# A change to a kernel

A Trainium2 kernel in Tile for eight cores. Each change is traced through the code before it is run; then its result is given, and at the end why.

## The inputs

From the reference program:

~~~python
D_MODEL = 1024
BATCH = 1
SEQ = 2048
DEPTH = 2
HEAD_DIM = 64
ATTN_WIDTH = D_MODEL
N_Q_HEADS = ATTN_WIDTH // HEAD_DIM
N_KV_HEADS = N_Q_HEADS // 4
Q_PER_KV = N_Q_HEADS // N_KV_HEADS
KV_WIDTH = N_KV_HEADS * HEAD_DIM
WINDOW = 128
ATTN_BLOCK = 128
D_INNER = D_MODEL
SSM_HEAD_DIM = 64
N_SSM_HEADS = D_INNER // SSM_HEAD_DIM
N_SSM_GROUPS = 2
SSM_HEADS_PER_GROUP = N_SSM_HEADS // N_SSM_GROUPS
D_STATE = 128
CONV_WIDTH = 4
CHUNK = 128
CONV_CH = D_INNER + 2 * N_SSM_GROUPS * D_STATE
MIX_WIDTH = ATTN_WIDTH + D_INNER
IN_SPLITS = tuple(int(s) for s in np.cumsum([ATTN_WIDTH, KV_WIDTH, KV_WIDTH, ATTN_WIDTH, D_INNER, CONV_CH]))
IN_WIDTH = IN_SPLITS[-1] + N_SSM_HEADS
DEEPNORM_ALPHA = (2.0 * DEPTH) ** 0.25
DEEPNORM_BETA = (8.0 * DEPTH) ** -0.25
LN_EPS = 1e-5
RMS_EPS = 1e-5
kernel_name = "hybrid_swa_sink_ssd_deepnorm"
_drawn_inputs = setup_float32
def setup_float32(seed: int = 0) -> dict:
    key = jax.random.key(0)
    ks = jax.random.split(key, 12)
    f32 = jnp.float32
    x = jax.random.normal(ks[0], (BATCH, SEQ, D_MODEL), f32)
    w_in = jax.random.normal(ks[1], (DEPTH, D_MODEL, IN_WIDTH), f32) * D_MODEL ** -0.5
    conv_w = jax.random.normal(ks[2], (DEPTH, CONV_WIDTH, CONV_CH), f32) * CONV_WIDTH ** -0.5
    conv_b = jax.random.normal(ks[3], (DEPTH, CONV_CH), f32) * 0.02
    dt0 = jnp.exp(jax.random.uniform(ks[4], (DEPTH, N_SSM_HEADS), f32) * (jnp.log(0.1) - jnp.log(0.001)) + jnp.log(0.001))
    dt_bias = dt0 + jnp.log(-jnp.expm1(-dt0))
    a_log = jnp.log(jax.random.uniform(ks[5], (DEPTH, N_SSM_HEADS), f32, 1.0, 16.0))
    d_skip = 1.0 + 0.1 * jax.random.normal(ks[6], (DEPTH, N_SSM_HEADS), f32)
    ssm_norm_w = 1.0 + 0.02 * jax.random.normal(ks[7], (DEPTH, D_INNER), f32)
    sinks = jax.random.normal(ks[8], (DEPTH, N_Q_HEADS), f32)
    w_out = jax.random.normal(ks[9], (DEPTH, MIX_WIDTH, D_MODEL), f32) * (MIX_WIDTH ** -0.5 * DEEPNORM_BETA)
    ln_g = 1.0 + 0.02 * jax.random.normal(ks[10], (DEPTH, D_MODEL), f32)
    ln_b = 0.02 * jax.random.normal(ks[11], (DEPTH, D_MODEL), f32)
    return {"x": x, "w_in": w_in, "conv_w": conv_w, "conv_b": conv_b, "dt_bias": dt_bias,
            "a_log": a_log, "d_skip": d_skip, "ssm_norm_w": ssm_norm_w, "sinks": sinks,
            "w_out": w_out, "ln_g": ln_g, "ln_b": ln_b}
def setup_float32(seed=0):
    import zlib
    import numpy as np
    out = dict(_drawn_inputs(seed))
    spreads = {}
    factors = {'conv_b': 5.864, 'ssm_norm_w': 8.0, 'sinks': 67.087}
    for name, (base, spread) in spreads.items():
        noise = np.random.default_rng([zlib.crc32(name.encode()), seed]).standard_normal(out[name].shape)
        drawn = base * np.exp(spread * noise) if base else spread * noise
        out[name] = __import__('jax').numpy.asarray(drawn.astype(out[name].dtype))
    for name, factor in factors.items():
        out[name] = (out[name] * factor).astype(out[name].dtype)
    return out
def setup_inputs():
    return {k: jnp.asarray(v).astype(jnp.bfloat16) for k, v in setup_float32(0).items()}
~~~

## The kernel

This version passes the check below. Parts that the changes do not touch are left out, as marked.

~~~python
import numpy as np
import ml_dtypes
import concourse.bass as bass
import concourse.tile as tile
from concourse import mybir
from concourse.libnrt import PhysicalAddress, get_dma_mask_from_physical, logical_to_physical_core_id
F32 = mybir.dt.float32
BF16 = mybir.dt.bfloat16
U8 = mybir.dt.uint8
ALU = mybir.AluOpType
ACTF = mybir.ActivationFunctionType
AX = mybir.AxisListType
GROUPS = [list(range(8))]
ALPHA = (2.0 * 2) ** 0.25
NBUF = 8
MANUAL = {mybir.EngineType.PE, mybir.EngineType.DVE}
def input_shard_spec():
    return {}
def _constants():
    p = np.arange(128)
    bf = ml_dtypes.bfloat16
    r, c = p[:, None], p[None, :]
    le = (r <= c).astype(np.float32)
    gt = (r > c).astype(np.float32)
    cbf = np.zeros((128, 512), bf)
    cbf[:, 0:128] = np.eye(128).astype(bf)
    cbf[:, 128:256] = le.astype(bf)
    cbf[:, 256:384] = gt.astype(bf)
    mask = np.broadcast_to((c <= r)[:, None, :], (128, 2, 128)).astype(np.uint8).reshape(128, 256)
    cbf[:, 384:512] = np.ascontiguousarray(mask).view(bf)
    cf = np.concatenate([((r - c) % 128).astype(np.float32), le, gt, np.ones((128, 128), np.float32)], 1)
    core = np.zeros((8, 128, 8), np.float32)
    for k in range(8):
        core[k, :, 0] = 0.0 if k == 0 else 1.0
        core[k, :, 4] = 1.0e30 if k == 0 else 0.0
        for t in range(3):
            if k > 0:
                core[k, 3 * (k - 1) + t, 1 + t] = 1.0
    return {"cbf": cbf, "cf": cf, "core": core}
def kernel(tc, ins, outs):
    nc = tc.nc
    V, S, G, T, SY = nc.vector, nc.scalar, nc.gpsimd, nc.tensor, nc.sync
    cons = {k: nc.inline_tensor(v, name="c_" + k) for k, v in _constants().items()}
    x, w_in, w_out = ins["x"], ins["w_in"], ins["w_out"]
    out = outs[0]
    from contextlib import ExitStack
    with ExitStack() as st:
        cp = st.enter_context(tc.sbuf_pool(name="const", bufs=1))
        wp = st.enter_context(tc.sbuf_pool(name="wts", bufs=NBUF))
        lp = st.enter_context(tc.sbuf_pool(name="layer", bufs=1))
# ... lines 51 to 53 left out
        ptp = st.enter_context(tc.psum_pool(name="ptp", bufs=2))
        pid_s = SY.partition_id()
        pid_g = G.partition_id()
        def mm_tile():
            return pmm.tile([128, 512], F32, name="mm", tag="mm")
        def s_tile(i):
            return psS.tile([128, 512], F32, name=f"S{i % 2}", tag=f"S{i % 2}")
        def tp_tile():
            return ptp.tile([128, 1024], BF16, name="tp", tag="tp")
        xtok = [lp.tile([128, 1024], BF16, name=f"xtok{b}", tag=f"xtok{b}") for b in range(2)]
        cbf = cp.tile([128, 512], BF16, name="cbf")
        S.dma_start(out=cbf[:], in_=cons["cbf"][:, :])
        cf = cp.tile([128, 512], F32, name="cf")
        dist = cf[:, 0:128]
        ident, le_b, gt_b = cbf[:, 0:128], cbf[:, 128:256], cbf[:, 256:384]
        mask_u8 = cbf[:, 384:512].bitcast(U8).rearrange("p (a t) -> p a t", a=2)
        WCH = []
        orders = ((1024, 0, 512, 4608, 3584, 4096, 2560, 3072, 1536, 2048),
                  (1024, 2560, 3072, 0, 512, 4608, 3584, 4096, 1536, 2048))
        for l in range(2):
            WCH += [(l, c) for c in orders[l]] + [(l, -1 - r) for r in range(4)]
        wtile = {}
        wnext = [0]
        def load_next(parts=1, after=None, early=0, between=None, columns=False):
            i = wnext[0]
            if i >= len(WCH):
                return
            wnext[0] += 1
            l, c0 = WCH[i]
            if c0 >= 0:
                t = wp.tile([128, 8, 512], BF16, name="w", tag="w")
                src = w_in[l, :, c0:c0 + 512].rearrange("(k p) c -> p k c", p=128)
                if after is not None:
                    G.tensor_copy(t[0:1, 0, 0:1], after)
                if columns:
                    for q in range(2):
                        cs = slice(q * 256, (q + 1) * 256)
                        SY.dma_start(out=t[:, :, cs], in_=src[:, :, cs])
                    parts = 0
                n = 8 // max(parts, 1)
                for q in range(parts):
                    if between is not None and q == 1:
                        between()
                    (S if q < early else SY).dma_start(out=t[:, q * n:(q + 1) * n, :], in_=src[:, q * n:(q + 1) * n, :])
            else:
                r0 = (-1 - c0) * 512
                t = wp.tile([128, 4, 1024], BF16, name="w", tag="w")
                SY.dma_start(out=t[:], in_=w_out[l, r0:r0 + 512, :].rearrange("(c p) m -> p c m", p=128))
            wtile[(l, c0)] = t
        load_x = lambda: [SY.dma_start(out=xtok[b][:], in_=x[0, bass.ds(pid_s * 256 + 128 * b, 128), :])
                          for b in range(2)]
        load_next(4, early=1, between=load_x)
        halo24 = lp.tile([3, 1024], BF16, name="halo3", tag="halo0")
        SY.dma_start(out=halo24[:], in_=x[0, bass.ds((pid_s * 256 + 2045) % 2048, 3), :])
        core = cp.tile([128, 8], F32, name="core")
        SY.dma_start(out=core[:], in_=cons["core"][bass.ds(pid_s, 1), :, :].rearrange("o p t -> (o p) t"))
        load_next(columns=True)
        SY.dma_start(out=cf[:], in_=cons["cf"][:, :])
        vrA = cp.tile([120, 128], BF16, name="vrA")
        G.dma_start(out=vrA[96:120, :], in_=ins["conv_b"].rearrange("l (c p) -> (l c) p", p=128))
        G.dma_start(out=vrA[0:96, :], in_=ins["conv_w"].rearrange("l k (c p) -> (l k c) p", p=128))
        wdt2 = cp.tile([128, 2, 8, 16], BF16, name="wdt2")
        SY.dma_start(out=wdt2[:, 0], in_=w_in[0, :, 5120:5136].rearrange("(k p) c -> p k c", p=128))
        b4 = cp.tile([128, 4, 32], BF16, name="b4")
        for i, nm in enumerate(("dt_bias", "a_log", "d_skip", "sinks")):
            G.dma_start(out=b4[:, i, :], in_=ins[nm].rearrange("l h -> (l h)").partition_broadcast(128))
        for _ in range(2):
            load_next()
        vrB = cp.tile([16, 128], BF16, name="vrB")
        G.dma_start(out=vrB[0:8, :], in_=ins["ln_g"][0].rearrange("(c p) -> c p", p=128))
        G.dma_start(out=vrB[8:16, :], in_=ins["ln_b"][0].rearrange("(c p) -> c p", p=128))
        def build_diag(l):
            d = lp.tile([128, 48, 128], BF16, name="diag", tag="diag")
            for t0, t1 in ((8, 12), (0, 8)):
                for k in range(4):
                    G.affine_select(out=d[:, k * 12 + t0:k * 12 + t1, :],
                                    in_=cwb[:, l * 48 + k * 12 + t0:l * 48 + k * 12 + t1].unsqueeze(2)
                                    .to_broadcast([128, t1 - t0, 128]),
                                    compare_op=ALU.is_equal, fill=0.0, base=0, pattern=[[0, t1 - t0], [-1, 128]],
                                    channel_multiplier=1)
            return d
        def open_exchange(l):
            kvall = lp.tile([128, 8, 512], BF16, name="kvall", tag="kvall")
            stin = lp.tile([128, 8, 132], BF16, name="stin", tag="stin")
            prev = lp.tile([128, 8, 128], BF16, name="prev", tag="prev")
            outs_ = [kvall, stin, prev]
            if l == 0:
                outs_.append(lp.tile([24, 1024], BF16, name="halo_n", tag="halo1"))
            cm = tc.collective(replica_groups=GROUPS, shared_outs=[t[:] for t in outs_], sems=len(outs_))
            return cm, cm.__enter__(), outs_
        def exchange(cc, i, dst, src, **how):
            inc = cc.remote_dma_broadcast_einops(dst[:], src, remote_sem=cc.sems[i], **how)
            cc.wait_inc(cc.sems[i], inc, acquire=[dst[:]])
# ... lines 147 to 160 left out
        def v_project(l, xT, vsb, hm, b):
            wkv = wtile[(l, 1024)]
            ps = mm_tile()
            for k in range(8):
                T.matmul(ps[:, 0:256], lhsT=xT[:, k, 4 + 128 * b:132 + 128 * b],
                         rhs=wkv[:, k, 256:512], start=k == 0, stop=k == 7)
            S.copy(vsb[:, b, :], ps[:, 0:256])
            if b == 1:
                S.copy(hm[:, 256:512], ps[:, 0:256])
        def k_project(l, xT, kT, kTs, hm, t0=0, t1=256):
# ... lines 171 to 185 left out
            def v_step(b, k):
                T.matmul(pv[b][:, 0:256], lhsT=xT[:, k, 4 + 128 * b:132 + 128 * b],
                         rhs=wkv[:, k, 256:512], start=k == 0, stop=k == 7)
# ... lines 189 to 207 left out
        def zs_project(l, xT, gzs, b, n, k0=0, k1=8):
            wz = wtile[(l, 2560 + 512 * n)]
            if k0 == 0:
                zps[n] = s_tile(n)
            ps = zps[n]
            for k in range(k0, k1):
                T.matmul(ps[:], lhsT=xT[:, k, 4 + 128 * b:132 + 128 * b], rhs=wz[:, k, :],
                         start=k == 0, stop=k == 7)
            if k1 < 8:
                return
            th = sp.tile([128, 512], BF16, name="th5", tag="b1", bufs=4)
            S.activation(th[:], ps[:], ACTF.Tanh, scale=0.5)
            V.scalar_tensor_tensor(gzs[:, b, n * 512:(n + 1) * 512], th[:], 1.0, ps[:], ALU.add, ALU.mult)
        region = st.enter_context(tc.manual_schedule(engines=MANUAL))
        idle = lp.tile([128, 512], BF16, name="idle", tag="qT0")
        V.memset(idle[:], 0.0)
        def warm_up(n):
            ps = mm_tile()
            for _ in range(n):
                T.matmul(ps[:], lhsT=idle[:, 0:128], rhs=idle[:], start=True, stop=True)
        ones = cp.tile([1, 256], BF16, name="ones")
        V.memset(ones[:], 1.0)
        warm = cp.tile([1, 8], F32, name="warm")
        S.activation(warm[:], ones[:, 0:8], ACTF.Exp)
        xT = lp.tile([128, 8, 260], BF16, name="xT", tag="xT")
        warm_up(8)
        for b in range(2):
            for i, copy in enumerate((V.tensor_copy, S.copy)):
                tp = tp_tile() if i == 0 else psS.tile([128, 1024], BF16, name="tpS", tag=f"S{b}")
                for k in range(4):
                    T.transpose(tp[:, k * 128:(k + 1) * 128], xtok[b][:, (4 * i + k) * 128:(4 * i + k + 1) * 128], ident)
                copy(xT[:, 4 * i:4 * i + 4, 4 + 128 * b:132 + 128 * b],
                     tp[:, 0:512].rearrange("p (k t) -> p k t", k=4))
        cm, cc, ex_outs = open_exchange(0)
        for l in range(2):
            last = l == 1
            def bcd(nm, tag):
                t = lp.tile([128, 1024], BF16, name=tag, tag=tag)
                G.dma_start(out=t[:], in_=ins[nm][l].partition_broadcast(128))
                return t
            def bch(ap):
                return ap.unsqueeze(2).to_broadcast([128, 16, 64])
            def bc8(ap):
                return ap.unsqueeze(2).to_broadcast([128, 8, 64])
            def bc2(ap):
                return ap.unsqueeze(1).to_broadcast([128, 2, 16])
            kT = lp.tile([128, 2, 256], BF16, name="kT", tag="kT")
            kTs = lp.tile([128, 2, 256], BF16, name="kTs", tag="kTs")
            vsb = lp.tile([128, 2, 256], BF16, name="vsb", tag="vsb")
            hm = lp.tile([128, 512], BF16, name="hm", tag="hm")
            gzs = lp.tile([128, 2, 1024], BF16, name="gzs", tag="gzs")
            if l == 0:
                kv_project(l, xT, kT, kTs, vsb, hm)
            else:
                v_project(l, xT, vsb, hm, 0)
                zs_project(l, xT, gzs, 0, 0)
                k_project(l, xT, kT, kTs, hm, 0, 128)
                ln_T_prev(1)
                zs_project(l, xT, gzs, 0, 1)
                k_project(l, xT, kT, kTs, hm, 128, 256)
                v_project(l, xT, vsb, hm, 1)
            if l == 1:
                load_next()
            if l == 0:
                tp = tp_tile()
                T.transpose(tp[:, :120], vrA[:], ident[:120, :120])
                cwb = cp.tile([128, 96], BF16, name="cwb")
                V.tensor_scalar(cwb[:], tp[:, :96], 0.5, None, ALU.mult)
                cbb = cp.tile([128, 24], F32, name="cbb")
                V.tensor_scalar(cbb[:], tp[:, 96:120], 0.5, None, ALU.mult)
                distB = cp.tile([128, 128], F32, name="distB")
                V.scalar_tensor_tensor(distB[:], cf[:, 128:256], core[:, 4:5], dist, ALU.mult, ALU.add)
                V.copy_predicated(distB[:], mask_u8[:, 0, :], dist)
                sel = cp.tile([24, 3], BF16, name="sel")
                V.tensor_copy(sel[:], core[0:24, 1:4])
                flag = core[:, 0:1]
                sel3 = cp.tile([3, 3], BF16, name="sel3")
                V.tensor_scalar(sel3[:], ident[0:3, 0:3], core[0:3, 0:1], None, ALU.mult)
                bf = cp.tile([128, 4, 2, 16], F32, name="bf")
                V.tensor_copy(bf[:].rearrange("p a l h -> p (a l h)"), b4[:].rearrange("p a h -> p (a h)"))
                ae = cp.tile([128, 2, 16], F32, name="ae")
                S.activation(ae[:], bf[:, 1], ACTF.Exp)
                V.tensor_scalar(ae[:], ae[:], -1.0, None, ALU.mult)
                nsink = cp.tile([128, 2, 16], F32, name="nsink")
                V.tensor_scalar(nsink[:], bf[:, 3], -1.0, None, ALU.mult)
                dcol = cp.tile([128, 2, 8], F32, name="dcol")
                for a in range(2):
                    V.tensor_copy(dcol[64 * a:64 * a + 64], bf[64 * a:64 * a + 64, 2].rearrange(
                        "p l (k a) -> p l k a", a=2)[:, :, :, a])
                neghalf = cp.tile([128, 2], F32, name="neghalf")
                V.memset(neghalf[:], -0.5)
                eps = cp.tile([128, 1], F32, name="eps")
                V.memset(eps[:], 1.0e-5)
                alibi = [cp.tile([128, 8, 128], F32, name=f"alibi{kp}") for kp in range(2)]
                def set_alibi(eng, kp, d):
                    for h in range(8):
                        eng.tensor_scalar(alibi[kp][:, h, :], d, float(2.0 ** (-8.0 * (8 * kp + h + 1) / 16)), None,
                                          ALU.mult)
                G.dma_start(out=wdt2[:, 1], in_=w_in[1, :, 5120:5136].rearrange("(k p) c -> p k c", p=128))
            if l == 1:
                cm, cc, ex_outs = open_exchange(l)
            kvall, stin, prev = ex_outs[:3]
            exchange(cc, 0, kvall, hm[:], repeat="R p f -> S p R f")
            if l == 0:
                for _ in range(NBUF - 3):
                    load_next(1, hm[0:1, 0:1])
            diag = build_diag(l)
            diagD = lp.tile([128, 8, 128], BF16, name="diagD", tag="diagD")
            G.affine_select(out=diagD[:], in_=dcol[:, l, :].unsqueeze(2).to_broadcast([128, 8, 128]),
                            compare_op=ALU.is_equal, fill=0.0, base=0, pattern=[[0, 8], [-1, 128]],
                            channel_multiplier=1)
            wdt = wdt2[:, l]
            dt = lp.tile([128, 2, 16], F32, name="dt", tag="dt")
            dA = lp.tile([128, 2, 16], F32, name="dA", tag="dA")
            dAb = lp.tile([128, 2, 16], BF16, name="dAb", tag="dAb")
            def softplus():
                pd = mm_tile()
                for b in range(2):
                    for k in range(8):
                        T.matmul(pd[:, b * 16:b * 16 + 16], lhsT=xT[:, k, 4 + 128 * b:132 + 128 * b], rhs=wdt[:, k, :],
                                 start=k == 0, stop=k == 7)
                u = sp.tile([128, 2, 16], F32, name="u", bufs=1)
                V.tensor_tensor(u[:], pd[:, 0:32].rearrange("p (b h) -> p b h", b=2), bc2(bf[:, 0, l, :]), ALU.add)
                e1 = sp.tile([128, 2, 16], F32, name="e1", bufs=1)
                V.scalar_tensor_tensor(e1[:], u[:], -1.0, u[:], ALU.mult, ALU.min)
                S.activation(e1[:], e1[:], ACTF.Exp)
                S.activation(e1[:], e1[:], ACTF.Ln, bias=1.0)
                S.activation(warm[:], e1[0:1, 0, 0:8], ACTF.Exp)
                return u, e1
            def softplus_end(u, e1):
                V.scalar_tensor_tensor(dt[:], u[:], 0.0, e1[:], ALU.max, ALU.add)
                V.tensor_tensor(dA[:], dt[:], bc2(ae[:, l, :]), ALU.mult)
                V.tensor_copy(dAb[:], dA[:])
            ex = lp.tile([128, 3, 2, 16], F32, name="ex", tag="ex")
            ecs, dte, cdec = ex[:, 0], ex[:, 1], ex[:, 2]
            dd0 = lp.tile([128, 16], F32, name="dd0", tag="dd0")
            def cumsums():
                pc = mm_tile()
                for i in range(3):
                    T.matmul(pc[:, i * 32:(i + 1) * 32], lhsT=cf[:, 128 + i * 128:256 + i * 128],
                             rhs=dA[:].rearrange("p b h -> p (b h)"), start=True, stop=True)
                S.activation(ex[:].rearrange("p a b h -> p (a b h)"), pc[:, 0:96], ACTF.Exp)
                V.tensor_tensor(dd0[:], dte[:, 0, :], cdec[:, 1, :], ALU.mult)
            def halo_cols():
                ph = mm_tile()
                for k in range(8):
                    T.matmul(ph[:, k * 3:(k + 1) * 3], lhsT=halo24[:, k * 128:(k + 1) * 128], rhs=sel[:] if l > 0 else sel3[:],
                             start=True, stop=True)
                if l == 0:
                    V.tensor_copy(xT[:, :, 1:4], ph[:, 0:24].rearrange("p (k t) -> p k t", k=8))
                else:
                    fb = sp.tile([128, 8], F32, name="fb", bufs=1)
                    V.tensor_scalar(fb[:], lnc[:, 8:16], flag, None, ALU.mult)
                    for k in range(8):
                        V.tensor_scalar(xT[:, k, 1:4], ph[:, k * 3:(k + 1) * 3], lnc[:, k:k + 1],
                                        fb[:, k:k + 1], ALU.mult, ALU.add)
            xsT = lp.tile([128, 8, 256], BF16, name="xsT", tag="xsT")
            bcT = lp.tile([128, 4, 256], BF16, name="bcT", tag="bcT")
            xrs = {}
            def xproj(c):
                wx = wtile[(l, 3584 + 512 * (c // 4))]
                ps = s_tile(0) if c == 7 else mm_tile()
                o = (c % 4) * 128
                for k in range(8):
                    T.matmul(ps[:, :259], lhsT=wx[:, k, o:o + 128], rhs=xT[:, k, 1:260],
                             start=k == 0, stop=k == 7)
                xr = sp.tile([128, 260], BF16, name="xr", bufs=3)
                S.copy(xr[:, 0:259], ps[:, :259])
                xrs[c] = xr
                if c % 4 == 3:
                    load_next()
            def xconv(c):
                xr = xrs.pop(c)
# ... lines 381 to 385 left out
                th = sp.tile([128, 256], BF16, name="th", bufs=3)
                S.activation(th[:], pcv[:, :256], ACTF.Tanh, bias=bias)
                hb = sp.tile([128, 256], BF16, name="hb", bufs=2)
                S.activation(hb[:], pcv[:, :256], ACTF.Identity, bias=bias)
                dst = xsT[:, c, :] if c < 8 else bcT[:, c - 8, :]
                if c in (8, 9, 10, 11, 0, 1, 2, 3, 4, 5):
                    hu = sp.tile([128, 256], F32, name="hu", bufs=2)
                    G.tensor_tensor(hu[:], th[:], hb[:], ALU.mult)
                    G.tensor_tensor(dst, hu[:], hb[:], ALU.add)
                else:
                    V.scalar_tensor_tensor(dst, th[:], 1.0, hb[:], ALU.add, ALU.mult)
            qTs = [lp.tile([128, 4, 256], BF16, name=f"qT{kp}", tag=f"qT{kp}") for kp in range(2)]
            def q_tile(kp, g):
                wq = wtile[(l, 512 * kp)]
                ps = mm_tile()
                for k in range(8):
                    T.matmul(ps[:, :256], lhsT=wq[:, k, g * 128:(g + 1) * 128],
                             rhs=xT[:, k, 4:260], start=k == 0, stop=k == 7)
                S.activation(qTs[kp][:, g, :], ps[:, :256], ACTF.Copy, scale=-0.125)
                if g == 3 and (l == 1 or kp == 1):
                    if l == 0:
                        load_next(1, qTs[1][0:1, 3, 0:1])
                    load_next()
            kvh = lp.tile([128, 768], BF16, name="kvh", tag="kvh")
            def halo_kv():
                G.tensor_copy(kvh[:, 256:768],
                              kvall[:].rearrange("p r f -> p (r f)")[:, bass.ds(((pid_g + 7) % 8) * 512, 512)])
                G.tensor_copy(kvh[64:128, 0:256], kvh[0:64, 256:512])
                G.tensor_copy(kvh[0:64, 0:256], kvh[64:128, 256:512])
            acc = {}
            def att_a(kp, b, gp):
                kv = 2 * kp + gp
                qT = qTs[kp]
                if gp == 0:
                    acc[kp, b] = (sp.tile([128, 8], F32, name="mx"), sp.tile([128, 8], F32, name="sm"))
                mx, sm = acc[kp, b]
                pe = sp.tile([128, 4, 128], F32, name="pe", tag="f2", bufs=2)
                P = sp.tile([128, 4, 128], BF16, name="P")
                Ss = [psS.tile([128, 2, 256], F32, name=f"S{s}", tag=f"S{s}") for s in range(2)]
                for gi in range(2):
                    for s in range(2):
                        pr = slice(64 * s, 64 * s + 64)
                        ks = kT if s == gp else kTs
                        lq = qT[pr, 2 * gp + gi, b * 128:(b + 1) * 128]
                        if b == 1:
                            T.matmul(Ss[s][:, gi, :], lhsT=lq, rhs=ks[pr, kp, 0:256], start=True, stop=True)
                        else:
                            kh = 256 if s == gp else 0
                            T.matmul(Ss[s][:, gi, 0:128], lhsT=lq, rhs=kvh[pr, kh + kp * 128:kh + (kp + 1) * 128],
                                     start=True, stop=True)
                    if b == 0:
                        for s in range(2):
                            pr = slice(64 * s, 64 * s + 64)
                            ks = kT if s == gp else kTs
                            lq = qT[pr, 2 * gp + gi, b * 128:(b + 1) * 128]
                            T.matmul(Ss[s][:, gi, 128:256], lhsT=lq, rhs=ks[pr, kp, 0:128],
                                     start=True, stop=True)
                for s in range(2):
                    V.copy_predicated(Ss[s][:, :, 0:128], mask_u8, Ss[s][:, :, 128:256])
                    for gi in range(2):
                        h = 4 * kv + 2 * gi + s
                        i, j = 2 * s + gi, 4 * gp + 2 * gi + s
                        V.tensor_tensor_reduce(pe[:, i, :], Ss[s][:, gi, 0:128], alibi[kp][:, h - 8 * kp, :],
                                               op0=ALU.add, op1=ALU.min, scale=1.0,
                                               scalar=nsink[:, l, h:h + 1], accum_out=mx[:, j:j + 1])
                        S.activation(P[:, i, :], pe[:, i, :], ACTF.Exp, bias=mx[:, j:j + 1], scale=-1.0,
                                     accum_out=sm[:, j:j + 1])
                acc[kp, b, gp] = P
                if gp == 1:
                    es = sp.tile([128, 8], F32, name="es")
                    V.tensor_tensor(es[:], bf[:, 3, l, 8 * kp:8 * kp + 8], mx[:], ALU.add)
                    S.activation(es[:], es[:], ACTF.Exp)
                    acc[kp, b, "es"] = es
            def att_b(kp, b, gp):
                P = acc.pop((kp, b, gp))
                tp = tp_tile()
                for i in range(4):
                    T.transpose(tp[:, i * 128:(i + 1) * 128], P[:, i, :], ident)
                tv = tp[:, 0:512].rearrange("p (i t) -> p i t", i=4)
                po = sp.tile([128, 4, 128], BF16, name="po")
                pp = sp.tile([128, 4, 128], BF16, name="pp")
                V.tensor_tensor(po[:], tv, le_b.unsqueeze(1).to_broadcast([128, 4, 128]), ALU.mult)
                V.tensor_tensor(pp[:], tv, gt_b.unsqueeze(1).to_broadcast([128, 4, 128]), ALU.mult)
                acc[kp, b, gp, 1] = (po, pp)
            an = {}
            def att_c(kp, b, gp):
# ... lines 472 to 478 left out
                for s in range(2):
                    for gi in range(2):
                        i, j = 2 * s + gi, 4 * gp + 2 * gi + s
                        o = av[:, j * 64:(j + 1) * 64]
                        T.matmul(o, lhsT=po[:, i, :], rhs=vsb[:, b, kv * 64:(kv + 1) * 64],
                                 start=True, stop=False)
                        T.matmul(o, lhsT=pp[:, i, :], rhs=vprev, start=False, stop=True)
            def att_d(kp, b):
                av = acc[kp, b, "av"]
                mx, sm = acc[kp, b]
                es = acc.pop((kp, b, "es"))
                den = sp.tile([128, 8], F32, name="den")
                V.tensor_tensor(den[:], sm[:], es[:], ALU.add)
                V.reciprocal(den[:], den[:])
                a_ = sp.tile([128, 8, 64], BF16, name="an", bufs=4)
                V.scalar_tensor_tensor(a_[:], av[:].rearrange("p (h d) -> p h d", h=8), 0.5,
                                       den[:].unsqueeze(2).to_broadcast([128, 8, 64]), ALU.mult, ALU.mult)
                an[kp, b] = a_
            gzt = {}
            def za_tile(kp, g):
                wz = wtile[(l, 1536 + 512 * kp)]
                if g == 0:
                    gzt[kp] = lp.tile([128, 4, 256], BF16, name=f"gz{kp}", tag=f"gz{kp}")
# ... lines 502 to 505 left out
                th = sp.tile([128, 256], BF16, name="th", bufs=3)
                S.activation(th[:], ps[:, :256], ACTF.Tanh, scale=0.5)
                V.scalar_tensor_tensor(gzt[kp][:, g, :], th[:], 1.0, ps[:, :256], ALU.add, ALU.mult)
                if g == 3:
                    load_next()
            def gate(kp, b):
                tp = tp_tile()
                for g in range(4):
                    T.transpose(tp[:, g * 128:(g + 1) * 128],
                                an[kp, b][:, 2 * g:2 * g + 2, :].rearrange("p h d -> p (h d)"), ident)
                V.tensor_tensor(attT[kp][:, :, b * 128:(b + 1) * 128], tp[:, 0:512].rearrange("p (g t) -> p g t", g=4),
                                gzt[kp][:, :, b * 128:(b + 1) * 128], ALU.mult)
            xdt, btok = {}, {}
            def b_tok(c):
                tb = tp_tile()
                for g in range(2):
                    T.transpose(tb[:, g * 128:(g + 1) * 128], bcT[:, g, c * 128:(c + 1) * 128], ident)
                bt = sp.tile([128, 256], BF16, name="btok")
                S.copy(bt[:], tb[:, 0:256])
                btok[c] = bt
            def x_tok(c, g):
                tp = tp_tile()
                for k in range(4):
                    T.transpose(tp[:, k * 128:(k + 1) * 128], xsT[:, 4 * g + k, c * 128:(c + 1) * 128], ident)
                if g == 0:
                    xdt[c] = lp.tile([128, 16, 64], BF16, name=f"xdt{c}", tag=f"xdt{c}")
                hs = slice(8 * g, 8 * g + 8)
                V.tensor_tensor(xdt[c][:, hs, :], tp[:, 0:512].rearrange("p (h d) -> p h d", h=8),
                                bc8(dt[:, c, hs]), ALU.mult)
            xds = {}
            def x_decay(eng, c, g, f):
                e = sp.tile([128, 8, 64], BF16, name="xdd", tag="xdd", bufs=4)
                hs = slice(8 * g, 8 * g + 8)
                eng.tensor_tensor(e[:], xdt[c][:, hs, :], bc8(f[:, hs]), ALU.mult)
                xds[c, g] = e
            msg = lp.tile([128, 8, 132], BF16, name="msg", tag="msg")
            def states(g):
                ps = mm_tile()
                for c in (0, 1):
                    T.matmul(ps[:], lhsT=btok[c][:, g * 128:(g + 1) * 128],
                             rhs=xds[c, g][:].rearrange("p h d -> p (h d)"), start=c == 0, stop=c == 1)
                S.copy(msg[:, g * 4:(g + 1) * 4, 0:128], ps[:].rearrange("p (o f) -> p o f", o=4))
            def send_states():
                dec = sp.tile([128, 8, 2], F32, name="dec", bufs=1)
                V.tensor_tensor(dec[:], cdec[:, 0, :].rearrange("p (o h) -> p o h", o=8),
                                cdec[:, 1, :].rearrange("p (o h) -> p o h", o=8), ALU.mult)
                V.tensor_copy(msg[:, :, 128:130], dec[:])
                V.tensor_tensor(msg[:, :, 130:132], dec[:], msg[:, :, 128:130], ALU.subtract)
                exchange(cc, 1, stin, msg[:], rearrange="R p S f -> S p R f")
            scans = {}
            def scan(r0, r1):
                if r0 == 0:
                    carry = sp.tile([128, 8, 2, 64], F32, name="carry", tag="f4")
                    V.memset(carry[:, 0, :, :], 0.0)
                    rdec = sp.tile([128, 8, 2], F32, name="rdec", bufs=1)
                    V.tensor_tensor(rdec[:], stin[:, :, 128:130], stin[:, :, 130:132], ALU.add)
                    scans[0] = carry, rdec, lp.tile([128, 8, 128], BF16, name="pmsg", tag="pmsg")
                carry, rdec, pmsg = scans[0]
                for r in range(r0, r1):
                    for h in range(2):
                        V.scalar_tensor_tensor(carry[:, r + 1, h, :], carry[:, r, h, :], rdec[:, r, h:h + 1],
                                               stin[:, r, h * 64:(h + 1) * 64], ALU.mult, ALU.add)
                lo = r0 + 1 if r0 else 0
                (V if r1 == 7 else G).tensor_copy(pmsg[:, lo:r1 + 1, :], carry[:, lo:r1 + 1].rearrange("p r h d -> p r (h d)"))
# ... lines 570 to 572 left out
            def decay_cb(c):
                pcb = mm_tile()
                for g in range(2):
                    T.matmul(pcb[:, g * 128:(g + 1) * 128], lhsT=bcT[:, g, c * 128:(c + 1) * 128],
                             rhs=bcT[:, 2 + g, c * 128:(c + 1) * 128], start=True, stop=True)
                cbms[c] = pcb
            def decay_cbm(c):
                pcb = cbms[c]
                cbms[c] = sp.tile([128, 2, 128], BF16, name="cbm")
                V.tensor_tensor(cbms[c][:], pcb[:, 0:256].rearrange("p (g t) -> p g t", g=2),
                                le_b.unsqueeze(1).to_broadcast([128, 2, 128]), ALU.mult)
            def decay_q(c, q4):
                hs = slice(q4 * 4, q4 * 4 + 4)
                R = sp.tile([128, 4, 128], BF16, name="R", tag="R", bufs=4)
# ... lines 587 to 589 left out
                ps = mm_tile()
                T.matmul(ps[:], lhsT=gt_b, rhs=R[:].rearrange("p h t -> p (h t)"), start=True, stop=True)
                lx = sp.tile([128, 4, 128], BF16, name="lx", tag="b1", bufs=4)
                S.activation(lx[:].rearrange("p h t -> p (h t)"), ps[:], ACTF.Exp)
# ... lines 594 to 596 left out
            def own_state():
                for g in range(2):
                    x_decay(G, 0, g, dte[:, 0, :])
                for g in range(2):
                    hs = slice(g * 8, g * 8 + 8)
                    ps = mm_tile()
                    T.matmul(ps[:], lhsT=btok[0][:, g * 128:(g + 1) * 128],
                             rhs=xds[0, g][:].rearrange("p h d -> p (h d)"), start=True, stop=True)
                    S.copy(s0[:, hs, :].rearrange("p h d -> p (h d)"), ps[:])
            pv0 = prev[:].rearrange("p o (h d) -> p (o h) d", h=2)
            def prev_state():
                tmp1 = sp.tile([128, 16, 64], F32, name="tmp1", tag="f4")
                G.tensor_tensor(tmp1[:], pv0, bch(cdec[:, 0, :]), ALU.mult)
                G.tensor_tensor(prev1, tmp1[:], s0, ALU.add)
            t1s, gts, sss = {}, {}, {}
            def y_off(c, g):
                hs = slice(g * 8, g * 8 + 8)
                pvc = pv0 if c == 0 else prev1
                po_ = s_tile(0) if c == 0 and g == 0 else mm_tile()
                T.matmul(po_[:], lhsT=bcT[:, 2 + g, c * 128:(c + 1) * 128],
                         rhs=pvc[:, hs, :].rearrange("p h d -> p (h d)"), start=True, stop=True)
                t1 = sp.tile([128, 8, 64], BF16, name="t1", tag="b1", bufs=4)
                V.tensor_tensor(t1[:], po_[:].rearrange("p (h d) -> p h d", h=8), bc8(ecs[:, c, hs]), ALU.mult)
                t1s[c, g] = t1
            def y_all(c, g):
                if g == 0:
                    gts[c] = sp.tile([128, 2, 512], BF16, name="gt", tag="b2", bufs=2)
                    sss[c] = sp.tile([128, 2], F32, name="ss")
# ... lines 625 to 629 left out
                for h in range(8):
                    T.matmul(py[:, h * 64:(h + 1) * 64], lhsT=mid[:, 16 * c + g * 8 + h, :],
                             rhs=xdt[c][:, g * 8 + h, :], start=False, stop=False)
                T.matmul(py[:], lhsT=ident, rhs=t1s[c, g][:].rearrange("p h d -> p (h d)"), start=False, stop=True)
                V.tensor_tensor(gt[:, g, :], py[:], gzs[:, c, g * 512:(g + 1) * 512], ALU.mult)
                sq = sp.tile([128, 512], BF16, name="sq", tag="P")
                S.activation(sq[:], gt[:, g, :], ACTF.Square, scale=512.0 ** -0.5, accum_out=ss[:, g:g + 1])
            gns, ssmT = {}, {}
            def y_rs(c):
                gt, ss = gts[c], sss[c]
                rs = sp.tile([128, 2], F32, name="rs")
                G.tensor_scalar(rs[:], ss[:], 4.0e-5, None, ALU.add)
                G.tensor_tensor(rs[:], rs[:], neghalf[:], ALU.pow)
                gns[c] = rs
            def y_norm(c):
                gt, rs = gts[c], gns[c]
                gn = sp.tile([128, 1024], BF16, name="gn", tag="b2", bufs=2)
                for g in range(2):
                    V.scalar_tensor_tensor(gn[:, g * 512:(g + 1) * 512], gt[:, g, :], rs[:, g:g + 1],
                                           wnb[:, g * 512:(g + 1) * 512], ALU.mult, ALU.mult)
                gns[c] = gn
            def y_T(c, halves=(0, 1)):
                for i in halves:
                    tag = (("vsb", "kT"), ("hm", "kTs"))[c][i]
                    tp = tp_tile()
                    for k in range(4):
                        T.transpose(tp[:, k * 128:(k + 1) * 128], gns[c][:, (4 * i + k) * 128:(4 * i + k + 1) * 128], ident)
                    ssmT[c, i] = lp.tile([128, 4, 128], BF16, name=f"ssmT{c}{i}", tag=tag)
                    S.copy(ssmT[c, i][:].rearrange("p k t -> p (k t)"), tp[:, 0:512])
            ops, rr = {}, {}
            def out_part(b, n, i0, i1):
                if i0 == 0:
                    ops[b, n] = (psS.tile([128, 512], F32, name=f"S{n}", tag=f"S{n}") if b == 0 else mm_tile())
# ... lines 663 to 670 left out
                if i1 == 16:
                    if n == 0:
                        rr[b] = (sp.tile([128, 1024], F32, name="r", tag="f4"),
                                 sp.tile([128, 4 if last and b == 1 else 2, 6], F32, name=f"bst{b}", bufs=1))
                    r, bst = rr[b]
                    V.scalar_tensor_tensor(r[:, n * 512:(n + 1) * 512], xtok[b][:, n * 512:(n + 1) * 512],
                                           float(ALPHA), ps[:], ALU.mult, ALU.add)
                    if last and b == 1:
                        for q in range(2 * n, 2 * n + 2):
# ... lines 680 to 682 left out
            def out_quarter(q, i0, i1):
# ... lines 684 to 690 left out
                if i1 == 16:
                    r, bst = rr[1]
                    V.scalar_tensor_tensor(r[:, cs], xtok[1][:, cs], float(ALPHA), ops[q][:, 0:256],
                                           ALU.mult, ALU.add)
                    V.bn_stats(bst[:, q, :], r[:, cs])
            def ln_stats(b):
                r, bst = rr[b]
                mv = sp.tile([128, 2], F32, name="mv")
                V.bn_aggr(mv[:], bst[:].rearrange("p a b -> p (a b)"))
                rstd = sp.tile([128, 1], F32, name="rstd")
                if last and b == 1:
                    S.activation(rstd[:], mv[:, 1:2], ACTF.Sqrt, bias=eps[:])
                else:
                    G.tensor_scalar(rstd[:], mv[:, 1:2], 1.0e-5, None, ALU.add)
                    G.tensor_tensor(rstd[:], rstd[:], neghalf[:, 0:1], ALU.pow)
                return r, mv, rstd
            nrms = {}
            def ln_mid(b):
                r, mv, rstd = ln_stats(b)
                nrm = sp.tile([128, 1024], BF16, name="nrm", tag="nrm")
                V.tensor_scalar(nrm[:], r[:], mv[:, 0:1], rstd[:], ALU.subtract, ALU.mult)
                nrms[b] = nrm
                if b == 1:
                    exchange(cc, 3, ex_outs[3], nrm[125:128, :], repeat="R p f -> S (R p) f")
            def ln_T(b):
                nrm = nrms[b]
                tps = [tp_tile() for _ in range(2)]
                for k in range(8):
                    T.transpose(tps[k // 4][:, k % 4 * 128:(k % 4 + 1) * 128], nrm[:, k * 128:(k + 1) * 128], ident)
                for k in (0, 4, 1, 5, 2, 6, 3, 7):
                    dst = xT_n[:, k, 4 + 128 * b:132 + 128 * b]
                    src = tps[k // 4][:, k % 4 * 128:(k % 4 + 1) * 128]
                    if k >= 4:
                        S.activation(dst, src, ACTF.Identity, bias=lnc[:, 8 + k:9 + k], scale=lnc[:, k:k + 1])
                    else:
                        V.tensor_scalar(dst, src, lnc[:, k:k + 1], lnc[:, 8 + k:9 + k], ALU.mult, ALU.add)
            pieces = {0: [(0, 512), (512, 1024)], 1: [(0, 256), (256, 512), (512, 1024)]}
            def ln_last(b):
                r, mv, rstd = ln_stats(b)
                obf = lp.tile([128, 1024], BF16, name=f"ob{b}", tag=f"xdt{b}")
                rr[b] = (r, rstd, obf, mv)
                ln_center(b, *pieces[b][0])
                if b == 0:
                    ln_center(b, *pieces[b][1])
                else:
                    V.reciprocal(rstd[:], rstd[:])
            def ln_center(b, c0, c1):
                r, rstd, obf, mv = rr[b]
                cs = slice(c0, c1)
                V.scalar_tensor_tensor(r[:, cs], r[:, cs], mv[:, 0:1], lng[:, cs], ALU.subtract, ALU.mult)
            def fin_of(b, c0, c1):
                return fins[2 * b + c0 // 512][:, :, c0 % 512:c0 % 512 + c1 - c0]
            def ln_send(b):
                r, rstd, obf, mv = rr[b]
                sends = []
                for n, (c0, c1) in enumerate(pieces[b]):
                    cs = slice(c0, c1)
                    if b == 1 and n:
                        ln_center(b, c0, c1)
                    V.scalar_tensor_tensor(obf[:, cs], r[:, cs], rstd[:], lnb[:, cs], ALU.mult, ALU.add)
                    sends.append((2 * b + n, fin_of(b, c0, c1), obf[:, cs]))
                send_to_root(fcc, sends)
            def store_all():
                for arm in tc.Switch({mybir.EngineType.SP: pid_s}, 8):
                    if arm == 0:
                        for b in range(2):
                            ov = out[0].rearrange("(r b p) d -> b p r d", r=8, b=2)[b]
                            for c0, c1 in pieces[b]:
                                cs = slice(c0, c1)
                                SY.dma_start(out=ov[:, 0, cs], in_=rr[b][2][:, cs])
                                SY.dma_start(out=ov[:, 1:8, cs], in_=fin_of(b, c0, c1)[:, 1:8, :])
            for g in range(4):
                q_tile(0, g)
                if g == 1:
                    ue = softplus()
                    if l == 0:
                        set_alibi(V, 0, dist)
                        set_alibi(V, 1, dist)
            att_a(0, 1, 0)
            softplus_end(*ue)
            halo_cols()
            q_tile(1, 0)
            q_tile(1, 1)
            q_tile(1, 2)
            att_a(0, 1, 1)
            q_tile(1, 3)
            att_b(0, 1, 0)
            cumsums()
            if l == 0:
                tp = tp_tile()
                T.transpose(tp[:, :16], vrB[:], ident[:16, :16])
                lnc = cp.tile([128, 16], F32, name="lnc")
                V.tensor_copy(lnc[:], tp[:, :16])
            halo_kv()
            wnb, lng, lnb = bcd("ssm_norm_w", "wnb"), bcd("ln_g", "lng"), bcd("ln_b", "lnb")
            groups = [(0, 1, 0), (0, 1, 1), (1, 1, 0), (1, 1, 1), (0, 0, 0), (0, 0, 1), (1, 0, 0), (1, 0, 1)]
            tiles = [8, 9, 10, 11, 0, 1, 2, 3, 4, 5, 6, 7]
# ... lines 788 to 795 left out
            for i in range(2, 9):
                if i < 8:
                    att_a(*groups[i])
                if i in (2, 4):
                    set_alibi(V, i // 2 - 1, distB[:])
                if i == 8:
                    x_tok(1, 0)
# ... lines 803 to 813 left out
                if i % 2:
                    att_d(*groups[i - 2][:2])
                att_b(*groups[i - 1])
                for f, c in part[2 if i < 8 else 1:]:
                    f(c)
                if i == 4:
                    b_tok(0)
                if i == 5:
                    b_tok(1)
            for f, c in seq[pos:]:
                f(c)
            att_c(*groups[7])
            decay_cb(0)
            decay_cb(1)
            states(0)
            zs_project(l, xT, gzs, 1, 1, 0, 4)
            x_tok(0, 1)
            x_decay(G, 0, 1, dd0[:])
            x_tok(1, 1)
            x_decay(V, 1, 1, dte[:, 1, :])
            att_d(*groups[7][:2])
            decay_cbm(0)
            decay_cbm(1)
            zs_project(l, xT, gzs, 1, 1, 4, 8)
            zs_project(l, xT, gzs, 1, 0, 0, 4)
            states(1)
            send_states()
            if l == 0:
                set_alibi(V, 0, dist)
            zs_project(l, xT, gzs, 1, 0, 4, 8)
            if l == 0:
                zs_project(l, xT, gzs, 0, 1)
            load_next()
            mid = lp.tile([128, 48, 128], BF16, name="mid", tag="diag")
            s0 = mid[:, 32:40, :].rearrange("p a t -> p (a t)").rearrange("p (h d) -> p h d", h=16)
            prev1 = mid[:, 40:48, :].rearrange("p a t -> p (a t)").rearrange("p (h d) -> p h d", h=16)
            if l == 0:
                zs_project(l, xT, gzs, 0, 0)
            load_next()
            za_tile(0, 0)
            decay_q(0, 0)
            za_tile(0, 1)
            decay_q(0, 1)
            za_tile(0, 2)
# ... lines 858 to 863 left out
            late = lp.tile([128, 8, 256], BF16, name="late", tag="kvall")
# ... lines 865 to 874 left out
            if last:
                cm.__exit__(None, None, None)
                fins = [wp.tile([128, 8, 512], BF16, name="fin", tag="w") for _ in range(4)]
            gate(1, 0)
# ... lines 879 to 916 left out
            else:
                y_all(1, 1)
                y_rs(1)
                y_norm(1)
                set_alibi(V, 1, dist)
                out_part(0, 0, 8, 16)
                out_part(0, 1, 8, 16)
                xT_n = lp.tile([128, 8, 260], BF16, name="xT_n", tag="xT")
# ... lines 925 to 931 left out
                ln_mid(1)
            cm.__exit__(None, None, None)
            if last:
                store_all()
            for _ in range(4):
                load_next()
            if not last:
                xtok_n = [None, None]
                for b in range(2):
                    xtok_n[b] = lp.tile([128, 1024], BF16, name=f"xtok{b}", tag=f"xtok{b}")
                    G.tensor_tensor(xtok_n[b][:], nrms[b][:], lng[:], ALU.mult)
                    G.tensor_tensor(xtok_n[b][:], xtok_n[b][:], lnb[:], ALU.add)
                ln_T_prev = ln_T
                xT, xtok, halo24 = xT_n, xtok_n, ex_outs[3]
~~~

## The check

Each version is built for the chip and then run in the instruction-level simulator with its race detector on. The run must end, and the outputs must be finite and agree with the reference within bounds. A version can fail by a data race, a semaphore race, a deadlock, NaN or inf, wrong values, a read of memory that it has not written, or a refusal by the build. The simulator fills memory that was never written with NaN and refuses most reads of bytes that still belong to an earlier tile. Tile gives a tile its slot at its first write; tiles of one tag take their slots in the order in which the code first writes them, while other ready work may be reordered; a deadlock over slots is found when the kernel is built.

## Change 1, to the kernel above

~~~diff
--- before.py
+++ after.py
@@ -88,6 +88,8 @@
                 if columns:
                     for q in range(2):
                         cs = slice(q * 256, (q + 1) * 256)
+                        if q == 1:
+                            between()
                         SY.dma_start(out=t[:, :, cs], in_=src[:, :, cs])
                     parts = 0
                 n = 8 // max(parts, 1)
@@ -107,13 +109,13 @@
         SY.dma_start(out=halo24[:], in_=x[0, bass.ds((pid_s * 256 + 2045) % 2048, 3), :])
         core = cp.tile([128, 8], F32, name="core")
         SY.dma_start(out=core[:], in_=cons["core"][bass.ds(pid_s, 1), :, :].rearrange("o p t -> (o p) t"))
-        load_next(columns=True)
+        wdt2 = cp.tile([128, 2, 8, 16], BF16, name="wdt2")
+        load_next(columns=True, between=lambda: SY.dma_start(
+            out=wdt2[:, 0], in_=w_in[0, :, 5120:5136].rearrange("(k p) c -> p k c", p=128)))
         SY.dma_start(out=cf[:], in_=cons["cf"][:, :])
         vrA = cp.tile([120, 128], BF16, name="vrA")
         G.dma_start(out=vrA[96:120, :], in_=ins["conv_b"].rearrange("l (c p) -> (l c) p", p=128))
         G.dma_start(out=vrA[0:96, :], in_=ins["conv_w"].rearrange("l k (c p) -> (l k c) p", p=128))
-        wdt2 = cp.tile([128, 2, 8, 16], BF16, name="wdt2")
-        SY.dma_start(out=wdt2[:, 0], in_=w_in[0, :, 5120:5136].rearrange("(k p) c -> p k c", p=128))
         b4 = cp.tile([128, 4, 32], BF16, name="b4")
         for i, nm in enumerate(("dt_bias", "a_log", "d_skip", "sinks")):
             G.dma_start(out=b4[:, i, :], in_=ins[nm].rearrange("l h -> (l h)").partition_broadcast(128))
@@ -275,30 +277,31 @@
                 V.tensor_scalar(cwb[:], tp[:, :96], 0.5, None, ALU.mult)
                 cbb = cp.tile([128, 24], F32, name="cbb")
                 V.tensor_scalar(cbb[:], tp[:, 96:120], 0.5, None, ALU.mult)
-                distB = cp.tile([128, 128], F32, name="distB")
-                V.scalar_tensor_tensor(distB[:], cf[:, 128:256], core[:, 4:5], dist, ALU.mult, ALU.add)
-                V.copy_predicated(distB[:], mask_u8[:, 0, :], dist)
-                sel = cp.tile([24, 3], BF16, name="sel")
-                V.tensor_copy(sel[:], core[0:24, 1:4])
-                flag = core[:, 0:1]
-                sel3 = cp.tile([3, 3], BF16, name="sel3")
-                V.tensor_scalar(sel3[:], ident[0:3, 0:3], core[0:3, 0:1], None, ALU.mult)
                 bf = cp.tile([128, 4, 2, 16], F32, name="bf")
                 V.tensor_copy(bf[:].rearrange("p a l h -> p (a l h)"), b4[:].rearrange("p a h -> p (a h)"))
                 ae = cp.tile([128, 2, 16], F32, name="ae")
                 S.activation(ae[:], bf[:, 1], ACTF.Exp)
-                V.tensor_scalar(ae[:], ae[:], -1.0, None, ALU.mult)
+                alibi = [cp.tile([128, 8, 128], F32, name=f"alibi{kp}") for kp in range(2)]
                 nsink = cp.tile([128, 2, 16], F32, name="nsink")
-                V.tensor_scalar(nsink[:], bf[:, 3], -1.0, None, ALU.mult)
                 dcol = cp.tile([128, 2, 8], F32, name="dcol")
-                for a in range(2):
-                    V.tensor_copy(dcol[64 * a:64 * a + 64], bf[64 * a:64 * a + 64, 2].rearrange(
-                        "p l (k a) -> p l k a", a=2)[:, :, :, a])
                 neghalf = cp.tile([128, 2], F32, name="neghalf")
-                V.memset(neghalf[:], -0.5)
                 eps = cp.tile([128, 1], F32, name="eps")
-                V.memset(eps[:], 1.0e-5)
-                alibi = [cp.tile([128, 8, 128], F32, name=f"alibi{kp}") for kp in range(2)]
+                distB = cp.tile([128, 128], F32, name="distB")
+                sel = cp.tile([24, 3], BF16, name="sel")
+                flag = core[:, 0:1]
+                sel3 = cp.tile([3, 3], BF16, name="sel3")
+                def late_constants():
+                    V.tensor_scalar(ae[:], ae[:], -1.0, None, ALU.mult)
+                    V.tensor_scalar(nsink[:], bf[:, 3], -1.0, None, ALU.mult)
+                    for a in range(2):
+                        V.tensor_copy(dcol[64 * a:64 * a + 64], bf[64 * a:64 * a + 64, 2].rearrange(
+                            "p l (k a) -> p l k a", a=2)[:, :, :, a])
+                    V.memset(neghalf[:], -0.5)
+                    V.memset(eps[:], 1.0e-5)
+                    V.scalar_tensor_tensor(distB[:], cf[:, 128:256], core[:, 4:5], dist, ALU.mult, ALU.add)
+                    V.copy_predicated(distB[:], mask_u8[:, 0, :], dist)
+                    V.tensor_copy(sel[:], core[0:24, 1:4])
+                    V.tensor_scalar(sel3[:], ident[0:3, 0:3], core[0:3, 0:1], None, ALU.mult)
                 def set_alibi(eng, kp, d):
                     for h in range(8):
                         eng.tensor_scalar(alibi[kp][:, h, :], d, float(2.0 ** (-8.0 * (8 * kp + h + 1) / 16)), None,
@@ -761,9 +764,10 @@
                                 SY.dma_start(out=ov[:, 1:8, cs], in_=fin_of(b, c0, c1)[:, 1:8, :])
             for g in range(4):
                 q_tile(0, g)
-                if g == 1:
+                if g == 0:
                     ue = softplus()
                     if l == 0:
+                        late_constants()
                         set_alibi(V, 0, dist)
                         set_alibi(V, 1, dist)
             att_a(0, 1, 0)
@@ -831,10 +835,10 @@
             x_decay(G, 0, 1, dd0[:])
             x_tok(1, 1)
             x_decay(V, 1, 1, dte[:, 1, :])
+            zs_project(l, xT, gzs, 1, 1, 4, 8)
             att_d(*groups[7][:2])
             decay_cbm(0)
             decay_cbm(1)
-            zs_project(l, xT, gzs, 1, 1, 4, 8)
             zs_project(l, xT, gzs, 1, 0, 0, 4)
             states(1)
             send_states()
~~~

### Trace

1. Hunks in order.
   - `load_next`, `columns` branch: calls `between()` when `q == 1`, between the two column DMAs on SY.
   - Prologue: `wdt2` (tag `wdt2`, pool `const`) is created earlier; its layer-0 DMA becomes that `between`.
   - Layer-0 constants: tiles `alibi`, `nsink`, `dcol`, `neghalf`, `eps`, `distB`, `sel`, `sel3` stay. Their VectorE writes, and the negation of `ae`, move into `late_constants()`.
   - q loop: `softplus()` moves from `g == 1` to `g == 0`. `late_constants()` is called there for `l == 0`, ahead of both `set_alibi` calls.
   - After `x_decay(V, 1, 1, ...)`: `zs_project(l, xT, gzs, 1, 1, 4, 8)` moves ahead of `att_d`, `decay_cbm(0)` and `decay_cbm(1)`.

2. `between()` in the `columns` branch. Could it be called while it is None? Only one printed call passes `columns=True`, and it now passes a lambda. The trip q=0 loads columns 0:256. The trip q=1 runs the lambda once, then loads 256:512. `parts = 0` leaves the later `for q in range(parts)` empty, so its own `between` test is never reached. The lambda captures `wdt2`, which is bound on the line above the call. The DMA has the same source, the same shape [128, 8, 16] and the same queue as before. Nothing reads `wdt2[:, 0]` before `softplus()`. The Trainium skill's DMA page says completion is not FIFO per issuing engine, but Tile places a wait for the matmul reading these bytes, so position on the queue is not relied upon. Closed by that dependency.

3. `softplus()` at `g == 0`. The inputs are `xT`, `wdt`, `bf` and `warm`. `wdt = wdt2[:, l]` is bound before the loop. `bf` is still written by `V.tensor_copy(bf[:]...)` outside `late_constants`. Its `mm` tile `pd` now comes after q tile 0 instead of q tile 1; it is evacuated by `V.tensor_tensor(u[:], pd[:, 0:32]...)`, which needs only `pd` and `bf`. Later `mm` tiles in the loop are drained by ScalarE through `qTs`. ScalarE's `e1` activation needs VectorE's `scalar_tensor_tensor`, which follows `u` directly. No wait points back at a later q tile. The `pmm` pool's depth is left out, but the printed reader of `pd` does not depend on any later `mm` tile. In layer 1 the same call runs without the constants.

4. Each constant moved into `late_constants()`: where is its first reader in program order, against the call after `q_tile(0, 0)`?
   - `ae` negated: read by `softplus_end`, which follows the loop and `att_a(0, 1, 0)`. In time; the Exp that writes it stays early.
   - `nsink`: first read in `att_a`, after the loop.
   - `sel3`: read in `halo_cols`, after `softplus_end`. `sel` is read there in layer 1.
   - `flag` is only a view of `core`, which a DMA loads.
   - `neghalf`: read in `y_rs` and `ln_stats`; `eps`: in `ln_stats`. Both are far later.
   - `distB`: read by `set_alibi(V, i // 2 - 1, distB[:])` in the group loop.
   - `alibi`: written by `set_alibi` after `late_constants()`, then read in `att_a`.
   - `dcol`: needs its own step, because a reader stands between the constants block and the loop.

5. `dcol`, layer 0. Order of the emitted lines:
   - the block makes `dcol = cp.tile([128, 2, 8], F32, name="dcol")`, with no write; `late_constants` is only defined;
   - next come `exchange(cc, 0, kvall, ...)`, the weight loads and `diag = build_diag(l)`;
   - then `G.affine_select(out=diagD[:], in_=dcol[:, l, :].unsqueeze(2).to_broadcast([128, 8, 128]), ...)` with l = 0;
   - only after `wdt`, `cumsums` and the other definitions does `q_tile(0, 0)` run, then `softplus()`, then `late_constants()` with the two `V.tensor_copy(dcol[64 * a:64 * a + 64], ...)`.
   
   Does an earlier write exist under another name? `dcol` comes from `const` with its own default tag, bufs=1, and the printed code writes it nowhere else. In bytes, 2·8·4 = 64 per partition, on partitions 0:64 for a=0 and 64:128 for a=1, all unwritten at that point.

6. Could scheduling turn this round? GpSimd is outside `MANUAL`, so its instructions may be moved among ready work. Tile takes dependencies from the access history in the order traced, however. The `affine_select` is traced first, so it has no producer to wait for; the later VectorE copies would be ordered after it as a write after a read. Delaying the read behind those copies is therefore not permitted by the traced order. The read gets no earlier data on any schedule: the tile has not had the first write that gives it a slot.

7. What the read would pick up: `compare_op=ALU.is_equal` keeps `in_` where the pattern matches, which is the diagonal of each of the 8 blocks of `diagD`, and fills 0.0 elsewhere. The diagonal carries `D` for the skip term. Never-written memory is NaN in the simulator, so the kept entries are the bad ones and the value is not discarded. The lines consuming `diagD` are left out, but the offending read occurs at the `affine_select` itself. In layer 1 `dcol[:, 1, :]` is written by then; layer 0 is hit first.

8. The `zs_project` move. For n=1, `zps[1]` was opened by the earlier half, `zs_project(..., 0, 4)`, in tag `S1`. The second half continues it with k = 4..7 and `stop` at 7. Between the halves `x_tok` uses tag `tp` only, in both versions. The moved half allocates `th5` (tag `b1`), while `att_d` and `decay_cbm` take `den`, `an` and `cbm`; the order within each tag is unchanged. On VectorE, the gating operation now precedes `att_d` and waits for Tanh on ScalarE, which waits for the four matmuls. Those matmuls follow `x_tok(1, 1)` on TensorE and need nothing from `att_d`. The `pcb` banks are held slightly longer, but the half takes no `mm` tile; `states(1)`, the next `mm` user, still comes after both `decay_cbm`. No cycle appears.

9. Weighing. The DMA move, the earlier softplus, the other seven sets of constants and the `zs_project` move are each closed by a line above. The fault is `dcol`: its layer-0 reader for `diagD` is traced ahead of its only writers, now inside `late_constants()`. It holds on every schedule and precedes any output. NaN spreading through the skip term is the consequence if the access is let through, and a builder refusal is conceivable since the tile has no slot; the direct description is a read of memory never written. The forecast is a failure of that kind.

Verdict before the run: it reads memory that it has not written, or goes out of bounds (chance of passing: 3 in 100).

### Result

The version read memory that it had not written, or went out of bounds.

~~~text
concourse.bass_interp.WorkerFailure: Worker process crashed during simulation: 1 (exit code 1), 2 (exit code 1), 3 (exit code 1), 4 (exit code 1), 5 (exit code 1), 6 (exit code 1), 7 (exit code 1), 8 (exit code 1)
Worker 1 raised RuntimeError: Attempt to read data for sbuf tensor dcol_270 (id: 40) accessed memory that's uninitialized
(The other workers' errors are in this exception's `raised`, and on stderr.)
~~~

## Trying a fix

Step 5 found it: `dcol_270` in worker 1's message is the `dcol` that layer 0's `diagD` selection reads before `late_constants()` runs. Both half-copies must precede that read; they need only `bf`, so they return beside the tile while everything else stays late.

~~~diff
--- before.py
+++ after.py
@@ -285,4 +285,7 @@
                 nsink = cp.tile([128, 2, 16], F32, name="nsink")
                 dcol = cp.tile([128, 2, 8], F32, name="dcol")
+                for a in range(2):
+                    V.tensor_copy(dcol[64 * a:64 * a + 64], bf[64 * a:64 * a + 64, 2].rearrange(
+                        "p l (k a) -> p l k a", a=2)[:, :, :, a])
                 neghalf = cp.tile([128, 2], F32, name="neghalf")
                 eps = cp.tile([128, 1], F32, name="eps")
@@ -294,7 +297,4 @@
                     V.tensor_scalar(ae[:], ae[:], -1.0, None, ALU.mult)
                     V.tensor_scalar(nsink[:], bf[:, 3], -1.0, None, ALU.mult)
-                    for a in range(2):
-                        V.tensor_copy(dcol[64 * a:64 * a + 64], bf[64 * a:64 * a + 64, 2].rearrange(
-                            "p l (k a) -> p l k a", a=2)[:, :, :, a])
                     V.memset(neghalf[:], -0.5)
                     V.memset(eps[:], 1.0e-5)
~~~

The two copies write all 128 partitions of `dcol` for both layers before `affine_select` is traced, so the GpSimd read waits for them. No tile or byte is added, and `bf` is written just above. The other late constants have their printed readers after the call. What remains is a second fault in the earlier softplus or the moved `zs_project`, through left-out lines or the depth of `pmm`; neither shows a cycle in the printed code. Chance of passing: 90 in 100.

The patched version passed the check.

The run confirms the cause and cures the fault: `dcol` gets both writes before `diagD` is built, so the read waits for real data. It was not run on a chip. The patch gives up the deferral of these two copies only. The pass shows the earlier `softplus()`, the other late constants, the DMA move and the `zs_project` move working together; none was tested alone. No second place needs the same mend.

## Why change 1 failed

The check's rule decides: a version can fail by a read of memory that it has not written, as this `affine_select` makes of `dcol`. Tile draws its dependencies from accesses in the order traced, so a write traced after a read cannot supply it.

Before the change, the two copies stood in the layer-0 constants block, ahead of `diagD`, and gave the read its producer.

On a chip (not run) harm is to be expected: the diagonal entries kept by `is_equal` would be whatever SBUF held.

The trace in hindsight. Step 5 decided it. Two details are wrong without touching the verdict: step 1 counts `alibi` among the tiles whose writes move into `late_constants()`, though they stay in `set_alibi`, as step 4 says; and step 3 lists `warm` as an input of `softplus()`, which only writes it. Step 9's doubt whether the build would refuse the kernel is settled: it built, and the read was stopped in simulation. The patched version keeps the DMA move, the earlier `softplus()`, the other late constants and the `zs_project` move, so the closings in steps 2, 3, 4 and 8 are consistent with its pass. Step 3 did not know the depth of `pmm`, whose line is left out, and argued from the printed reader of `pd`; step 7 left the consumers of `diagD` open because their lines are left out.

To carry over. When writes of constants are moved into a function called later, list every reader of each tile between the old place and the call, those on other engines included, and check that a write is still traced before the first read.
